# A change to a kernel

A Trainium2 kernel in raw Bass. Each change is traced through the code before it is run; then its result is given, and at the end why.

## The inputs

From the reference program:

~~~python
D_MODEL = 1024
BATCH = 1
SEQ = 256
DEPTH = 2
GRID_W = 64
CTX_LEN = 256
N_MIXERS = 3
N_MOD = 9
FFN_HIDDEN = 256 * ((8 * D_MODEL + 767) // 768)
FFN_RESIDUAL = 0.5
DN_HEAD_DIM = 128
DN_HEADS = D_MODEL // DN_HEAD_DIM
DN_CONV = 5
DN_CHUNK = 64
SWA_HEAD_DIM = 64
SWA_HEADS = D_MODEL // SWA_HEAD_DIM
SWA_KV_HEADS = SWA_HEADS // 4
WINDOW = 128
ATTN_BLOCK = 128
RET_HEADS = 4
RET_QK_DIM = D_MODEL // RET_HEADS
RET_V_DIM = 2 * RET_QK_DIM
RET_CHUNK = 128
ROPE_BASE = 10000.0
EPS = 1e-6
DEPTH_2 = 1
MEM_LEN = 256
NEG_INF = -1e30
CONV_DIM = D_MODEL
CONV_KERNEL = 31
SSD_INNER = 2 * D_MODEL
SSD_HEAD_DIM = 64
SSD_HEADS = SSD_INNER // SSD_HEAD_DIM
SSD_GROUPS = 4
SSD_STATE = 128
SSD_CONV = 4
SSD_CHUNK = 128
SSD_XBC = SSD_INNER + 2 * SSD_GROUPS * SSD_STATE
ATTN_HEADS = 16
ATTN_KV_HEADS = 4
ATTN_HEAD_DIM = 64
ATTN_DIM = ATTN_HEADS * ATTN_HEAD_DIM
ATTN_KV_DIM = ATTN_KV_HEADS * ATTN_HEAD_DIM
ATTN_WINDOW = 128
REL_BUCKETS = 32
REL_MAX_DIST = 128
XATTN_HEADS = 4
def setup_inputs(seed=0):
    out = dict(first_inputs(seed))
    for name, value in second_inputs(seed + 1).items():
        if name != "x":
            out[name + "_2"] = value
    return out
def setup_inputs(seed=0):
    import zlib
    import numpy as np
    out = dict(_drawn_inputs(seed))
    spreads = {}
    factors = {'norm_g': 5.744,
     'dn_o_gain': 8.0,
     'swa_q_gain': 8.0,
     'swa_k_gain': 8.0,
     'swa_sink': 8.0,
     'rel_table_2': 28.777,
     'norm_mix_2': 4.604,
     'gate_bias_2': 31.88,
     'conv_dw_b_2': 31.827,
     'conv_ln_g_2': 39.525,
     'conv_ln_b_2': 184.73,
     'ssd_conv_b_2': 32.759,
     'ssd_D_2': 200.0,
     'ssd_norm_g_2': 30.564,
     'attn_q_norm_2': 8.0,
     'attn_k_norm_2': 8.0,
     'attn_sinks_2': 200.0,
     'norm_xattn_2': 8.0,
     'norm_mem_2': 8.0,
     'xattn_q_norm_2': 8.0,
     'xattn_k_norm_2': 8.0,
     'norm_mlp_2': 14.176}
    for name, (base, spread) in spreads.items():
        noise = np.random.default_rng([zlib.crc32(name.encode()), seed]).standard_normal(out[name].shape)
        drawn = base * np.exp(spread * noise) if base else spread * noise
        out[name] = __import__('jax').numpy.asarray(drawn.astype(out[name].dtype))
    for name, factor in factors.items():
        out[name] = (out[name] * factor).astype(out[name].dtype)
    return out
~~~

## The kernel

This version passes the check below. Parts that the changes do not touch are left out, as marked.

~~~python
from contextlib import ExitStack
import concourse.bass as bass
from concourse import mybir
F32 = mybir.dt.float32
F32R = mybir.dt.float32r
ACT = mybir.ActivationFunctionType
ALU = mybir.AluOpType
AX_X = mybir.AxisListType.X
P = 128
D = 1024
KT = D // P
CTX, LAT = 256, 256
TOK = CTX + LAT
# ... lines 14 to 17 left out
UNIT = 8
LANDS, SLOTS = 3, 4
# ... lines 20 to 26 stand in the diff
class Progress:
    def __init__(self, sem, steps, counted):
        self.sem, self.steps, self.counted, self.count = sem, steps, counted, 0
    def mark(self, *names):
        self.count += 1
        for name in names:
            assert self.steps.setdefault(name, self.count) == self.count, f"two steps are called {name}"
        return self.sem, 1
    def after(self, *name):
        if name not in self.steps:
            assert not self.counted, f"nothing makes {name}"
            return self.sem, 1
        return self.sem, self.steps[name]
# ... lines 40 to 70 left out
class Kit:
# ... lines 72 to 74 left out
        self.PE, self.AC, self.DV, self.PO = (
            Progress(sem(name), steps.setdefault(name, {}), counted)
            for name in ("pe_done", "act_done", "dve_done", "pool_done"))
# ... lines 78 to 86 left out
        self.B = [ctx.enter_context(nc.psum_tensor(f"bank{b}", [P, BANK], F32)) for b in range(8)]
        self.C = {}
# ... lines 89 to 107 left out
    def places(self):
        at = self.at
# ... lines 110 to 117 left out
        self.pieces = f("ada_pieces", 132, 256)
        self.qkv, self.z, self.convs = f("dn_qkv", 32, 24, TOK), f("dn_z", 80, KT, TOK), f("dn_convs", 96, 4, TOK)
# ... lines 120 to 131 stand in the diff
        self.q1, self.k1, self.v1 = f("swa_q", 32, KT, LAT), f("swa_k", 40, 2, TOK), f("swa_v", 44, 4, 256)
        self.o1_hi, self.o1_lo = r("swa_o_hi", 48, KT, LAT), r("swa_o_lo", 56, KT, LAT)
# ... lines 134 to 162 left out
def feed_act(k, act, limit):
    F = k.F
    while F.hi_made < limit:
# ... lines 166 to 169 left out
        k.nc.scalar.activation(k.WH[:, u % SLOTS, :], k.W[:, u % LANDS, :], ACT.Copy).then_inc(*k.AC.mark(("unit hi", u)))
        F.hi_made += 1
def feed_pool(k, pool, limit):
    F = k.F
    while F.lo_made < limit:
        u = F.lo_made
        pool.wait_ge(*k.AC.after("unit hi", u))
        k.nc.gpsimd.tensor_tensor(k.WL[:, u % SLOTS, :], k.W[:, u % LANDS, :], k.WH[:, u % SLOTS, :].bitcast(F32),
                                  ALU.subtract).then_inc(*k.PO.mark(("unit lo", u)))
# ... lines 179 to 184 left out
def tile_parts(k, pe, stream, tile, width=P):
    per = 1024 // width
    u, at = k.F.base[stream] + tile // per, tile % per * width
    if at == 0:
        pe.wait_ge(*k.PO.after("unit lo", u))
    return k.WH[:, u % SLOTS, at:at + width], k.WL[:, u % SLOTS, at:at + width]
def linear(k, pe, st, stream, n_tiles, depth, x, tokens, freed, ready=None, first=1, beside=None):
    nc = k.nc
    def one(n, d):
        t = d * first + n if n < first else n * depth + d
        w = tile_parts(k, pe, stream, t)
        mm = three(nc, k.B[n % 4][:, 0:tokens], w, x(d), d == 0, d == depth - 1)
        names = []
        if t % UNIT == UNIT - 1:
            names.append(("unit used", k.F.unit(stream, t)))
        if d == depth - 1:
            names.append((st, "acc", n))
        if names:
            mm.then_inc(*k.PE.mark(*names))
# ... lines 204 to 225 left out
    slot, before = ada_slot(u)
# ... lines 227 to 229 left out
    slot, before = ada_slot(u)
# ... lines 231 to 247 left out
        mm = nc.tensor.matmul(k.B[7][:, 8 * m:8 * m + 8], k.pieces[:, m * P:(m + 1) * P], k.C["sel"], start=True, stop=True)
# ... lines 249 to 261 left out
    at = slice(4 * u - 12, 4 * u + 4)
# ... lines 263 to 295 left out
def stat_pe(k, pe, st, d, tokens, bank=4):
    pe.wait_ge(*k.AC.after(st, "sq", d))
    for c in range(tokens // P):
        mm = k.nc.tensor.matmul(k.B[bank][:, c:c + 1], k.sq[:, d % 2, c * P:(c + 1) * P], k.C["ones"][:, 0:1],
                                start=d == 0 and c == 0, stop=d == KT - 1, skip_group_check=True)
# ... lines 301 to 308 left out
def sums_act(k, act, st, d, src, ready):
# ... lines 310 to 313 left out
    to = k.sq[:, d % 2, 0:tokens] if d else k.sqs[:, 0:tokens]
# ... lines 315 to 321 left out
def rms_act(k, act, st, tokens, bank=4):
# ... lines 323 to 325 left out
def spread_pe(k, pe, st, tokens, bank=5):
    pe.wait_ge(*k.DV.after(st, "r"))
    for c in range(tokens // P):
        mm = k.nc.tensor.transpose(k.B[bank][:, c * P:(c + 1) * P], k.rr[:, c:c + 1].to_broadcast([P, P]), k.C["ident"])
# ... lines 330 to 342 left out
def norm_x_dve(k, dve, st, d, src, work, tokens, bank=5):
# ... lines 344 to 351 left out
def norm_dve(k, dve, st, src, work, tokens, parts, bank=5):
# ... lines 353 to 416 left out
    def after(n):
        if beside is not None:
            beside(n)
# ... lines 420 to 446 left out
QKV, DN_TILES = 24, 33
flat = lambda t: t.rearrange("p a b -> p (a b)")
ck = lambda t, c: t[:, c * P:(c + 1) * P]
# ... lines 450 to 472 left out
                mm = nc.tensor.transpose(k.B[5][:, c * 32:(c + 1) * 32], k.abt[0:32, c * P:(c + 1) * P], k.C["ident"][0:32, 0:32])
# ... lines 474 to 490 left out
                    mm = nc.tensor.transpose(ck(k.B[bank], c), column(k.rr, m * 4 + c).to_broadcast([P, P]), k.C["ident"])
# ... lines 492 to 494 left out
def delta_act(k, act):
    nc, st = k.nc, "dn"
    B, dg, tmp = k.B, k.dg, k.ab_tmp
    ab = B[5][:, 0:128].rearrange("p (x w h) -> p x w h", w=2, h=8)
    for n in range(DN_TILES):
# ... lines 500 to 503 left out
        elif n <= QKV:
# ... lines 505 to 512 left out
            if m == 1:
                act.wait_ge(*k.DV.after(st, "|x|"))
                nc.scalar.activation(dg["beta"][:].rearrange("p (x h) -> p x h", h=8), ab[:, :, 1, :],
                                     ACT.Sigmoid).then_inc(*k.AC.mark((st, "beta")))
# ... lines 517 to 520 left out
            if m == 5:
                act.wait_ge(*k.DV.after(st, "to end"))
                nc.scalar.activation(dg["eg_neg"][:], B[5][:, 128:192], ACT.Exp).then_inc(*k.AC.mark((st, "eg")))
                nc.scalar.activation(dg["ea"][:], B[5][:, 192:256], ACT.Exp).then_inc(*k.AC.mark((st, "ea")))
                nc.scalar.activation(dg["ekd"][:], dg["ekd"][:], ACT.Exp).then_inc(*k.AC.mark((st, "ekd")))
# ... lines 526 to 528 left out
        else:
            m = n - 1 - QKV
            act.wait_ge(*k.PE.after(st, "acc", n))
# ... lines 532 to 550 left out
def delta_dve(k, dve):
    nc, st = k.nc, "dn"
    B, dg, tmp, C = k.B, k.dg, k.ab_tmp, k.C
    ab = B[5][:, 0:128].rearrange("p (x w h) -> p x w h", w=2, h=8)
    eights = lambda t: t.rearrange("p (x h) -> p x h", h=8)
    for n in range(1, DN_TILES):
        m = n - 1
        if m < QKV:
            dve.wait_ge(*k.PE.after(st, "acc", n))
# ... lines 560 to 566 left out
        if m == 2:
# ... lines 568 to 570 left out
            nc.vector.scalar_tensor_tensor(dg["g"][:], tmp[:, 3], -1.0, C["dn_a_log"], ALU.mult, ALU.mult).then_inc(*k.DV.mark((st, "g")))
        if m == 5:
            dve.wait_ge(*k.PE.after(st, "sums"))
            nc.vector.tensor_copy(dg["gc"][:], B[5][:, 128:192]).then_inc(*k.DV.mark((st, "gc")))
            dve.wait_ge(*k.DV.after(st, "gc"))
            nc.vector.tensor_tensor(dg["ekd"][:], B[5][:, 192:256], dg["gc"][:], ALU.subtract).then_inc(*k.DV.mark((st, "to end")))
        if m == 6:
            dve.wait_ge(*k.AC.after(st, "ekd"))
            nc.vector.tensor_scalar(dg["eg_neg"][:], dg["eg_neg"][:], -1.0, None, ALU.mult).then_inc(*k.DV.mark((st, "-eg")))
# ... lines 580 to 583 left out
        if m >= QKV:
            for j in (m - QKV, m - QKV + 8):
                dve.wait_ge(*k.PE.after(st, "spread", j))
                nc.vector.scalar_tensor_tensor(k.qkv[:, j, :], k.qkv[:, j, :], P ** -0.5 if j < 8 else 1.0, B[5 + j // 8][:],
                                               ALU.mult, ALU.mult).then_inc(*k.DV.mark((st, "normed", j)))
def four(k, bank, lhs, rhs, name):
    for c in range(CHUNKS):
        mm = k.nc.tensor.matmul(ck(bank, c), lhs[:, c, :], rhs[:, c, :], start=True, stop=True)
    mm.then_inc(*k.PE.mark(name))
# ... lines 593 to 601 stand in the diff
        mm = k.nc.tensor.transpose(ck(bank, c), src(c), k.C["ident"])
    mm.then_inc(*k.PE.mark(name))
def ktok(k, i):
    return k.qkv[:, 16 + i, :].rearrange("p (c n) -> p c n", c=CHUNKS)
def head_kv_pe(k, pe, i):
    if i == 0:
        pe.wait_ge(*k.DV.after("dn", "normed", 15))
    else:
        pe.wait_ge(*k.AC.after("head", i - 2, "wt", 1) if i >= 2 else k.DV.after("head", 0, "qkt", 1))
# ... lines 611 to 617 left out
def head_kq_pe(k, pe, i):
    kh, qh = k.qkv[:, 8 + i, :], k.qkv[:, i, :]
    for bank, rhs, name, d in ((k.B[6], kh, "kk", 0), (k.B[7], qh, "kq", 1)):
        pe.wait_ge(*k.AC.after("head", i, "egb", d))
        pe.wait_ge(*k.DV.after("head", i, "dd", d, 3))
# ... lines 623 to 640 stand in the diff
    pe.wait_ge(*k.AC.after("head", i, "ys", d))
    if i + 1 < DN_HEADS:
        pe.wait_ge(*k.DV.after("head", i + 1, "qkt", 1))
    four(k, k.B[6 + d], ktok(k, i), k.ps[d], ("head", i, "wT", d))
def head_vn_pe(k, pe, i, t, d):
    c = ORDER[d][t]
    if t:
        pe.wait_ge(*k.AC.after("head", i, "wt", d))
# ... lines 649 to 651 left out
def head_o_pe(k, pe, i, t, d):
    nc, c, p = k.nc, ORDER[d][t], i % 3
    if t == 0 and d == 0 and i:
        pe.wait_ge(*k.DV.after("head", i - 1, "gated"))
        pe.wait_ge(*k.AC.after("head", i - 1, "sq_o"))
    if t:
        nc.tensor.matmul(ck(k.B[4], c), k.S[d][:], k.qg[p][d][:, c, :], start=False, stop=False, skip_group_check=True)
    pe.wait_ge(*k.DV.after("head", i, "vnew", t, d))
    nc.tensor.matmul(ck(k.B[4], c), k.vnew[d][:], k.qkt[p][d][:, c, :], start=t == 0 and d == 0, stop=True,
                     skip_group_check=True).then_inc(*k.PE.mark(("head", i, "o", t, d)))
    if t < CHUNKS - 1:
        pe.wait_ge(*k.AC.after("head", i, "vnd", t, d))
        nc.tensor.matmul(ck(k.B[5], d), ktok(k, i)[:, c, :], k.vnd[d][:], start=True,
                         stop=True).then_inc(*k.PE.mark(("head", i, "ds", t, d)))
def head_stat_pe(k, pe, i):
    pe.wait_ge(*k.AC.after("head", i, "sq_o"))
    for c in range(CHUNKS):
        mm = k.nc.tensor.matmul(k.B[5][:, 256 + c:257 + c], ck(k.osq, c), k.C["ones"][:, 0:1], start=True, stop=True)
    mm.then_inc(*k.PE.mark(("head", i, "stat")))
def heads_pe(k, pe):
# ... lines 672 to 690 stand in the diff
            if i and s <= CHUNKS:
# ... lines 692 to 751 stand in the diff
    def tokens(i):
# ... lines 753 to 755 left out
        nc.scalar.activation(w4(k.vtok[i % 2]), B[6][:], ACT.Copy).then_inc(*k.AC.mark(("head", i, "vtok")))
        act.wait_ge(*k.PE.after("head", i, "kT"))
        nc.scalar.activation(k.qkv[:, 16 + i, :], B[7][:], ACT.Copy).then_inc(*k.AC.mark(("head", i, "ktok")))
    def growth(i, d):
        act.wait_ge(*k.PE.after("head", i, "gcb", d))
        if i >= 3:
            act.wait_ge(*k.PE.after("head", i - 3, "o", 3, d))
        nc.scalar.activation(w4(k.qg[i % 3][d]), B[6 + d][:], ACT.Exp).then_inc(*k.AC.mark(("head", i, "egb", d)))
# ... lines 764 to 779 stand in the diff
        at = slice(4 * (i + 1 - n), 4 * (i + 1))
        nc.scalar.activation(k.rms[:, at], k.ostat[:, at], ACT.Sqrt, scale=1.0 / P, bias=k.C["eps"]).then_inc(*k.AC.mark(("head", i, "rms")))
    tokens(0)
    for d in range(2):
# ... lines 784 to 803 stand in the diff
                    if i >= 2:
                        act.wait_ge(*k.PE.after("head", i - 2, "vn", 3, d))
                    nc.scalar.activation(w4(k.wt[d]), B[6 + d][:], ACT.Copy).then_inc(*k.AC.mark(("head", i - 1, "wt", d)))
            if i and s < CHUNKS:
                for d in range(2):
# ... lines 809 to 814 left out
                    nc.scalar.activation(k.vnd[d][:], k.vnew[d][:], ACT.Identity,
                                         scale=column(dg["ekd"], (d * 4 + c) * 8 + i - 1)).then_inc(*k.AC.mark(("head", i - 1, "vnd", s - 1, d)))
            if i and s == 5:
                act.wait_ge(*k.PE.after("head", i - 1, "o", 3, 1))
                nc.scalar.activation(k.osq[:], B[4][:], ACT.Square).then_inc(*k.AC.mark(("head", i - 1, "sq_o")))
            if i == 5 and s == 1:
                root(3, 4)
            if after and s == 2:
                tokens(i + 1)
            if after and s in (3, 4):
# ... lines 825 to 835 stand in the diff
    for i in range(DN_HEADS):
        act.wait_ge(*k.DV.after("head", i, "out"))
        nc.scalar.activation(k.o_hi[:, i, :], k.z[:, i, :], ACT.Copy).then_inc(*k.AC.mark(("head", i, "o hi")))
def heads_dve(k, dve):
    nc, B, dg, C = k.nc, k.B, k.dg, k.C
    w4 = lambda t: flat(t[:])
    per_chunk = lambda t, c, d, i: column(t, (c * 2 + d) * 8 + i)
    def differences(i, d):
        dve.wait_ge(*k.AC.after("head", i, "egb", d))
        if i >= 3:
            dve.wait_ge(*k.PE.after("head", i - 3, "o", 3, d))
        for c in range(CHUNKS):
            nc.vector.scalar_tensor_tensor(k.qkt[i % 3][d][:, c, :], ck(B[6 + d], c), column(dg["gc"], (d * 4 + c) * 8 + i),
                                           C["behind"][:, d, :], ALU.subtract, ALU.add).then_inc(*k.DV.mark(("head", i, "dd", d, c)))
# ... lines 850 to 859 stand in the diff
            dve.wait_ge(*k.AC.after("head", i, "egb", d))
            nc.vector.tensor_tensor(w4(k.qg[i % 3][d]), w4(k.qg[i % 3][d]), k.qkv[:, i, :], ALU.mult).then_inc(*k.DV.mark(("head", i, "qg", d)))
        for d in range(2):
            dve.wait_ge(*k.PE.after("head", i, "kq"))
            dve.wait_ge(*k.DV.after("head", i, "at", d, 3))
# ... lines 865 to 876 stand in the diff
                    dve.wait_ge(*k.PE.after("head", i - 1, "vn", s - 1, d) if s > 1 else k.PE.after("head", i - 1, "u", d))
                    if s > 1:
                        dve.wait_ge(*k.PE.after("head", i - 1, "ds", s - 2, d))
# ... lines 880 to 891 stand in the diff
                    dve.wait_ge(*k.PE.after("head", i - 1, "ds", s - 1, 1))
                    if s > 1:
                        dve.wait_ge(*k.DV.after("head", i - 1, "state", s - 2, d))
                        ins = nc.vector.scalar_tensor_tensor(k.S[d][:], k.S[d][:], column(dg["ea"], (d * 4 + c) * 8 + i - 1),
                                                             ck(B[5], d), ALU.mult, ALU.add)
                    else:
                        ins = nc.vector.tensor_copy(k.S[d][:], ck(B[5], d))
                    ins.then_inc(*k.DV.mark(("head", i - 1, "state", s - 1, d)))
            if after and s in (3, 4):
                differences(i + 1, s - 3)
            if after and s == 5:
                for d in range(2):
# ... lines 904 to 909 stand in the diff
                nc.vector.scalar_tensor_tensor(z, B[4][:], C["dn_o_gain"], z, ALU.mult, ALU.mult).then_inc(*k.DV.mark(("head", i - 1, "gated")))
        if i:
            dve.wait_ge(*k.PE.after("head", i - 1, "stat"))
            nc.vector.tensor_copy(k.ostat[:, 4 * i - 4:4 * i], B[5][:, 256:260]).then_inc(*k.DV.mark(("head", i - 1, "ostat")))
# ... lines 914 to 920 left out
def heads_end_dve(k, dve):
    nc = k.nc
    for half in range(2):
        at = slice(16 * half, 16 * half + 16)
        dve.wait_ge(*k.AC.after("head", 4 * half + 3, "rms"))
        nc.vector.reciprocal(k.rr[:, at], k.rms[:, at]).then_inc(*k.DV.mark(("head", 4 * half + 3, "r")))
    for i in range(DN_HEADS):
        z = k.z[:, i, :]
        dve.wait_ge(*k.PE.after("head", i, "spread"))
        nc.vector.tensor_tensor(z, z, k.B[4 + i % 4][:], ALU.mult).then_inc(*k.DV.mark(("head", i, "out")))
def heads_end_pool(k, pool):
    for i in range(DN_HEADS):
        pool.wait_ge(*k.AC.after("head", i, "o hi"))
        k.nc.gpsimd.tensor_tensor(k.o_lo[:, i, :], k.z[:, i, :], k.o_hi[:, i, :].bitcast(F32),
                                  ALU.subtract).then_inc(*k.PO.mark(("head", i, "o lo")))
# ... lines 936 to 941 left out
        self.n_tokens, self.first, self.blocks = n_tokens, first, blocks
# ... lines 943 to 949 left out
        mm = k.nc.tensor.matmul(k.B[bank][:, at + 2 * c:at + 2 * c + 2], k.sq[:, n % 2, c * P:(c + 1) * P], sel,
                                start=True, stop=True)
    mm.then_inc(*k.PE.mark((st, name + " stat", n)))
def small_spread_pe(k, pe, st, name, n, chunks, bank, col, to):
# ... lines 954 to 957 left out
            mm = k.nc.tensor.matmul(half(k.B[bank], hh)[:, to + c * P:to + (c + 1) * P], r, k.C["ident"], start=True, stop=True)
    mm.then_inc(*k.PE.mark((st, name + " spread", n)))
# ... lines 960 to 1063 left out
    nc, st, C = k.nc, w.st, k.C
# ... lines 1065 to 1102 left out
def window_heads_pe(k, pe, w):
    nc, st = k.nc, w.st
    q_done = "q roped" if w.rope else "q normed"
    def turned(n, x):
        a, b, kt = keys_of(w, x)
        pe.wait_ge(*k.DV.after(st, "p", n, x))
        if x >= 2 or n:
            pe.wait_ge(*k.AC.after(st, "pt", *((n, x - 2) if x >= 2 else (n - 1, x + 2))))
        for t in range(kt):
            mm = nc.tensor.transpose(k.B[4 + x % 2][:, blk(t)], w.sc[:, n % 2, x, blk(t)], k.C["ident"])
        mm.then_inc(*k.PE.mark((st, "pT", n, x)))
# ... lines 1114 to 1116 left out
        at = (2 * (n // 4) + hh) * HEAD
# ... lines 1118 to 1139 left out
def window_heads_act(k, act, w):
    nc, st = k.nc, w.st
    mx, nm, sums, es, tot, rt, sk = ([w.cols[:, p, m, :] for p in range(2)] for m in range(7))
# ... lines 1143 to 1163 left out
def window_heads_dve(k, dve, w, mask, fill=lambda n: None):
    nc, st = k.nc, w.st
    mx, nm, sums, es, tot, rt, sk = ([w.cols[:, p, m, :] for p in range(2)] for m in range(7))
# ... lines 1167 to 1218 left out
    for at in range(KT):
# ... lines 1220 to 1302 left out
        mm = three(k.nc, k.B[2][:, 0:LAT], tile_parts(k, pe, stream, t), (hi[:, d, :], lo[:, d, :]), d == 0, d == KT - 1)
    mm.then_inc(*k.PE.mark(("unit used", k.F.unit(stream, t)), (st, "acc", n)))
def beside_dve(k, dve, j):
    bank = k.B[2][:, 0:LAT]
# ... lines 1307 to 1334 left out
                mm = nc.tensor.transpose(k.B[5][:, blk(c)], k.rr[:, 8 + c:9 + c].to_broadcast([P, P]), k.C["ident"])
# ... lines 1336 to 1342 left out
                mm = nc.tensor.transpose(k.B[6][:, blk(c)], k.rr[:, 10 + c:11 + c].to_broadcast([P, P]), k.C["ident"])
# ... lines 1344 to 1350 left out
        mm = nc.tensor.transpose(k.B[1][:, t * 32:(t + 1) * 32], k.dtt[0:32, t * P:(t + 1) * P], k.C["ident"][0:32, 0:32])
# ... lines 1352 to 1407 left out
        mm = nc.tensor.transpose(k.B[4][:, g * P:(g + 1) * P], state_in(g)[:, 0:P], k.C["ident"])
# ... lines 1409 to 1453 left out
            mm = nc.tensor.transpose(k.B[3 + j % 2][:, blk(c)], k.xbc[:, j, blk(c)], k.C["ident"])
# ... lines 1455 to 1506 left out
def ssd_heads_act(k, act):
# ... lines 1508 to 1522 left out
    def decay(j):
        act.wait_ge(*k.DV.after("ssd", "dd", j, 3))
        nc.scalar.activation(flat(k.dec2[:, j % 3]), flat(k.dec2[:, j % 3]), ACT.Exp).then_inc(*k.AC.mark(("ssd", "dec", j)))
# ... lines 1526 to 1555 left out
def ssd_heads_dve(k, dve):
    nc, sg, C = k.nc, k.sg, k.C
# ... lines 1558 to 1599 left out
    pairs = t[:, 32:48].rearrange("p (g j c) -> p g j c", j=2, c=2)
# ... lines 1601 to 1622 left out
            mm = nc.tensor.transpose(k.B[4 + g][:, blk(c)], k.rr[:, 2 * g + c:2 * g + c + 1].to_broadcast([P, P]), k.C["ident"])
        if g == 0:
            for c in range(2):
                mm = nc.tensor.transpose(k.B[4][:, blk(2 + c)], k.rr[:, 8 + c:9 + c].to_broadcast([P, P]), k.C["ident"])
# ... lines 1627 to 1644 left out
    nc, C = k.nc, k.C
# ... lines 1646 to 1716 left out
    at = (0 if st == "cross k" else 8) + n // 2 * 2
# ... lines 1718 to 1721 left out
        mm = k.nc.tensor.matmul(k.B[7][:, at + c:at + c + 1], k.xsq[:, n % 2, blk(c)], k.C["ones"][:, 0:1],
                                start=n == 0 and c == 0, stop=n % 2 == 1, skip_group_check=True)
    mm.then_inc(*k.PE.mark((st, "stat", n)))
def cross_spread_pe(k, pe, st):
    at = 0 if st == "cross k" else 8
# ... lines 1727 to 1742 left out
    at = 0 if st == "cross k" else 8
# ... lines 1744 to 1766 left out
    at = 0 if st == "cross k" else 8
# ... lines 1768 to 1776 left out
def cross_heads_pe(k, pe):
# ... lines 1778 to 1786 left out
    def turned(x):
        pe.wait_ge(*k.DV.after("cross", "p", x))
        if x >= 2:
            pe.wait_ge(*k.AC.after("cross", "pt", x - 2))
        for t in range(2):
            mm = nc.tensor.transpose(k.B[4 + x % 2][:, blk(t)], k.xsc[:, x % 4, blk(t)], k.C["ident"])
        mm.then_inc(*k.PE.mark(("cross", "pT", x)))
# ... lines 1794 to 1812 left out
def cross_heads_act(k, act):
    nc = k.nc
    mx, nm, sums, rt = (k.xcols[:, n, :] for n in range(4))
# ... lines 1816 to 1834 left out
def cross_heads_dve(k, dve):
    nc = k.nc
    mx, nm, sums, rt = (k.xcols[:, n, :] for n in range(4))
# ... lines 1838 to 1908 left out
    norm, up, down, l, n, tokens, after, units = MLPS[st]
# ... lines 1910 to 1914 left out
    norm, up, down, l, n, tokens, after, units = MLPS[st]
# ... lines 1916 to 1918 left out
    norm, up, down, l, n, tokens, after, units = MLPS[st]
# ... lines 1920 to 1923 left out
    norm, up, down, l, n, tokens, after, units = MLPS[st]
# ... lines 1925 to 2093 left out
def pool_program(k, pool):
    norm = lambda st, where: norm_pool(k, pool, st, *where[1:])
    first, lat, second = first_norm(k, TOK), first_norm(k, LAT), second_norm(k)
# ... lines 2097 to 2129 left out
def sp_program(k, sp, out):
# ... lines 2131 to 2135 left out
    def level():
# ... lines 2137 to 2146 left out
    def mem():
        sp.wait_ge(*k.PE.after("attn out", "acc", KT - 1))
        sp.dma_start(k.mem[:], dram["late_mem"]).then_inc(k.mem_landed, 16)
    skew = k.nc.dram_tensor(f"skew{int(k.counted)}", [P, 16, 384], F32, kind="Internal").ap()
    late = {F.base["w_dn"] + 27: level, F.base["w_down10"] + 10: rope, F.base["w_swa_q"]: rel,
# ... lines 2152 to 2212 left out
def rows(a, *shape):
    import numpy as np
    return np.broadcast_to(a.reshape(shape), (P, *shape))
def shape_constants(c, t):
    import numpy as np
    f = np.float32
    j, i = np.arange(P)[:, None], np.arange(P)[None, :]
# ... lines 2220 to 2229 stand in the diff
    c["sel"] = (np.arange(P)[:, None] // 32 * 2 + np.arange(P)[:, None] % 32 - np.where(np.arange(P)[:, None] % 32 < 2, 0, 99) == np.arange(8)[None, :]).astype(f)
    c["sel64"] = (np.arange(P)[:, None] // HEAD == np.arange(2)[None, :]).astype(f)
    c["until"] = np.stack([a.astype(f) for a in ahead], 1)
# ... lines 2233 to 2239 stand in the diff
    c["rot"] = rot
    n = np.arange(LAT)
    inv = (f(10000.0) ** (-np.arange(16, dtype=f) / f(16))).astype(f)
    ang = np.concatenate([(n // 64).astype(f)[:, None] * inv, (n % 64).astype(f)[:, None] * inv], 1)
# ... lines 2244 to 2253 left out
def layout_first(I, c, t):
    import numpy as np
    two = lambda a: np.stack([a, a], -1)
# ... lines 2257 to 2262 left out
    dn = I["dn_w_in"][0]
# ... lines 2264 to 2280 left out
def layout_second(I, c, t):
    import numpy as np
    I = {n[:-2]: (a if n in ("mem_2", "rel_table_2") else a[0]) for n, a in I.items() if n.endswith("_2")}
# ... lines 2284 to 2328 left out
~~~

## The check

Each version is built for the chip and then run in the instruction-level simulator with its race detector on. The run must end, and the outputs must be finite and agree with the reference within bounds. A version can fail by a data race, a semaphore race, a deadlock, NaN or inf, wrong values, a read of memory that it has not written, or a refusal by the build. The simulator fills memory that was never written with NaN and refuses most reads of bytes that still belong to an earlier tile.

## Change 1, to the kernel above

~~~diff
--- before.py
+++ after.py
@@ -20,7 +20,8 @@
 KB = 1024
 ADA_FIRST = 8
 CHUNKS = TOK // P
-LEVELS = 7
+BLK, SMALL = 32, 5
+LAST = 6
 DN_HEADS = D // P
 ORDER = ((0, 1, 2, 3), (1, 0, 3, 2))
 INNER, GROUPS = 16, 4
@@ -120,12 +121,17 @@
         self.abt, self.ab_tmp = f("dn_abt", 104, TOK), f("dn_ab_tmp", 106, 4, 64)
         self.dg = {n: f("dn_" + n, 133 + .25 * m, 64) for m, n in enumerate(("g", "beta", "gc", "eg_neg", "ekd", "ea"))}
         self.o_hi, self.o_lo = r("dn_o_hi", 32, KT, TOK), r("dn_o_lo", 48, KT, TOK)
-        self.level = f("dn_level", 126, 2 * LEVELS, P)
+        self.level = f("dn_level", 126, 2 * SMALL + 1, BLK)
         two = lambda name, kb: [[f(f"dn_{name}{p}{d}", kb + 4 * p + 2 * d, CHUNKS, P) for d in range(2)] for p in range(2)]
         one = lambda name, kb: [f(f"dn_{name}{d}", kb + 2 * d, CHUNKS, P) for d in range(2)]
-        self.qkt, self.qg, self.lm, self.Y = two("qkt", 0) + [one("qkt2", 20)], two("qg", 8) + [one("qg2", 100)], one("lm", 16), two("y", 24)
+        small = lambda name, kb: [[f(f"dn_{name}{p}{d}", kb + p + .5 * d, CHUNKS, BLK) for d in range(2)] for p in range(2)]
+        self.qkt, self.qg, self.Y = two("qkt", 0) + [one("qkt2", 20)], two("qg", 8) + [one("qg2", 100)], one("y", 24)
+        self.lm = [f(f"dn_lm{d}", 16 + 2 * d, SMALL, CHUNKS, BLK) for d in range(2)]
+        self.yb, self.xb, self.ad = small("yb", 28), small("xb", 30), [f(f"dn_ad{d}", 134.5 + .5 * d, CHUNKS, BLK) for d in range(2)]
+        self.xt, self.pb = f("dn_xt", 127.5, CHUNKS, 64), [f(f"dn_pb{d}", 128.5 + .5 * d, CHUNKS, BLK) for d in range(2)]
+        self.p6 = f("dn_p6", 129.5, CHUNKS, 64)
         self.vtok = [f(f"dn_vtok{p}", 96 + 2 * p, CHUNKS, P) for p in range(2)]
-        self.at_, self.XT, self.ps, self.wt = one("at", 104), one("xt", 108), one("ps", 112), one("wt", 116)
+        self.at_, self.ps, self.wt = two("at", 104), one("ps", 112), one("wt", 116)
         self.vnew, self.vnd, self.S = ([f(f"dn_{n}{d}", 120 + m + .5 * d, P) for d in range(2)] for m, n in enumerate(("vnew", "vnd", "state")))
         self.osq, self.ostat = f("dn_osq", 124, TOK), f("dn_ostat", 123, 32)
         self.rope, self.window = f("rope", 124, 2, LAT), f("window", 126, 2, TOK)
@@ -593,9 +599,19 @@
 def quadrant(d):
     halves = slice(0, 64), slice(64, P)
     return halves[d], halves[1 - d]
-def four_last(k, bank, to, lhs, rhs, at, name):
+def block(b):
+    return slice(b * BLK, (b + 1) * BLK)
+def pairs(d):
+    return ((0, 1), (2, 3)) if d == 0 else ((1, 0), (3, 2))
+def blocks(k, bank, at, which, lhs, rhs, name):
     for c in range(CHUNKS):
-        mm = k.nc.tensor.matmul(bank[to, c * P + at:c * P + at + 64], lhs(c), rhs(c), start=True, stop=True)
+        for rows, to in which:
+            mm = k.nc.tensor.matmul(bank[block(to), at + c * BLK:at + (c + 1) * BLK], lhs(rows, to, c), rhs(rows, to, c), start=True, stop=True)
+    mm.then_inc(*k.PE.mark(name))
+EACH = [(b, b) for b in range(P // BLK)]
+def four_last(k, bank, to, lhs, rhs, name):
+    for c in range(CHUNKS):
+        mm = k.nc.tensor.matmul(bank[to, c * 64:c * 64 + 64], lhs(c), rhs(c), start=True, stop=True)
     mm.then_inc(*k.PE.mark(name))
 def turns(k, bank, src, name):
     for c in range(CHUNKS):
@@ -623,18 +639,42 @@
         for c in range(CHUNKS):
             mm = k.nc.tensor.matmul(ck(bank, c), ck(kh, c), ck(rhs, c), start=True, stop=True)
         mm.then_inc(*k.PE.mark(("head", i, name)))
-def head_first_turn_pe(k, pe, i, d):
-    pe.wait_ge(*k.PO.after("head", i, "y0", d))
-    if i:
-        pe.wait_ge(*k.DV.after("head", i - 1, "y", LEVELS - 1, d))
-    turns(k, k.B[d], lambda c: k.Y[i % 2][d][:, c, :], ("head", i, "yT", 0, d))
+def head_p_pe(k, pe, i, s, d):
+    p = i % 2
+    pe.wait_ge(*k.DV.after("head", i, "x", s - 1, d))
+    if s < SMALL:
+        pe.wait_ge(*k.PO.after("head", i, "lm", s, d))
+        if s == 1 and i:
+            pe.wait_ge(*k.DV.after("head", i - 1, "y", LAST, d))
+        blocks(k, k.B[d], 0, EACH, lambda r, q, c: k.lm[d][block(r), s - 1, c, :], lambda r, q, c: k.xb[p][d][block(r), c, :], ("head", i, "p", s, d))
+    elif s == SMALL:
+        blocks(k, k.B[d], 0, pairs(d), lambda r, q, c: k.at_[p][d][block(r), c, block(q)], lambda r, q, c: k.xb[p][d][block(r), c, :],
+               ("head", i, "p", s, d))
+    else:
+        r, q = quadrant(d)
+        pe.wait_ge(*k.PO.after("head", i, "xt", d))
+        four_last(k, k.B[d], q, lambda c: k.at_[p][d][r, c, q], lambda c: k.xt[r, c, :], ("head", i, "p", s, d))
+def head_dy_pe(k, pe, i, s, d):
+    p = i % 2
+    pe.wait_ge(*k.AC.after("head", i, "ps", s, d))
+    if s < SMALL:
+        blocks(k, k.B[d], 0, EACH, lambda r, q, c: k.pb[d][block(r), c, :], lambda r, q, c: k.yb[p][d][block(r), c, :], ("head", i, "dy", s, d))
+    elif s == SMALL:
+        second = [(q, r) for r, q in pairs(d)]
+        blocks(k, k.B[d], 0, second, lambda r, q, c: k.pb[d][block(r), c, :], lambda r, q, c: k.yb[p][d][block(r), c, :], ("head", i, "dy", s, d))
+        q = pairs(d)[d][1]
+        blocks(k, k.B[d], 128, [(q, q)], lambda r, q, c: k.yb[p][d][block(r), c, :], lambda r, q, c: k.pb[d][block(r), c, :], ("head", i, "dx", d))
+    else:
+        r, q = quadrant(d)
+        pe.wait_ge(*k.PO.after("head", i, "wide", d))
+        four_last(k, k.B[d], r, lambda c: k.p6[q, c, :], lambda c: k.Y[d][q, c, q], ("head", i, "dy", s, d))
 def head_u_pe(k, pe, i, d):
     nc = k.nc
-    pe.wait_ge(*k.DV.after("head", i, "y", LEVELS - 1, d))
+    pe.wait_ge(*k.DV.after("head", i, "y", LAST, d))
     if i:
         pe.wait_ge(*k.DV.after("head", i - 1, "vnew", 3, d))
     for c in range(CHUNKS):
-        mm = nc.tensor.matmul(ck(k.B[2 + d], c), k.Y[i % 2][d][:, c, :], k.vtok[i % 2][:, c, :], start=c == 0, stop=True,
+        mm = nc.tensor.matmul(ck(k.B[2 + d], c), k.Y[d][:, c, :], k.vtok[i % 2][:, c, :], start=c == 0, stop=True,
                               skip_group_check=True)
     mm.then_inc(*k.PE.mark(("head", i, "u", d)))
 def head_w_pe(k, pe, i, d):
@@ -672,19 +712,11 @@
     head_kv_pe(k, pe, 0)
     head_decay_pe(k, pe, 0)
     head_kq_pe(k, pe, 0)
-    for d in range(2):
-        head_first_turn_pe(k, pe, 0, d)
     for i in range(DN_HEADS + 1):
         levels, after = i < DN_HEADS, i + 1 < DN_HEADS
-        for s in range(1, LEVELS):
+        for s in range(1, LAST + 1):
             for d in range(2 if levels else 0):
-                pe.wait_ge(*k.PO.after("head", i, "lm", s, d))
-                pe.wait_ge(*k.AC.after("head", i, "x", s - 1, d))
-                if s < LEVELS - 1:
-                    four(k, k.B[d], k.lm[d], k.XT[d], ("head", i, "p", s, d))
-                else:
-                    r, q = quadrant(d)
-                    four_last(k, k.B[d], q, lambda c: k.lm[d][r, c, q], lambda c: k.XT[d][r, c, r], r.start, ("head", i, "p", s, d))
+                head_p_pe(k, pe, i, s, d)
             if s == 1 and i:
                 for d in range(2):
                     head_w_pe(k, pe, i - 1, d)
@@ -692,60 +724,76 @@
                 for d in range(2):
                     head_vn_pe(k, pe, i - 1, s - 1, d)
             for d in range(2 if levels else 0):
-                pe.wait_ge(*k.AC.after("head", i, "ps", s, d))
-                if s < LEVELS - 1:
-                    four(k, k.B[d], k.ps[d], k.Y[i % 2][d], ("head", i, "dy", s, d))
-                else:
-                    r, q = quadrant(d)
-                    four_last(k, k.B[d], r, lambda c: k.ps[d][q, c, r], lambda c: k.Y[i % 2][d][q, c, q], q.start, ("head", i, "dy", s, d))
+                head_dy_pe(k, pe, i, s, d)
             if i and s <= CHUNKS:
                 for d in range(2):
                     head_o_pe(k, pe, i - 1, s - 1, d)
             if i and s == 6:
                 head_stat_pe(k, pe, i - 1)
-            if after and s == 2:
+            if after and s == KV_SLOT:
                 head_kv_pe(k, pe, i + 1)
-            if after and s == 3:
+            if after and s == DECAY_SLOT:
                 head_decay_pe(k, pe, i + 1)
-            if after and s == 5:
+            if after and s == KQ_SLOT:
                 head_kq_pe(k, pe, i + 1)
-            for d in range(2 if levels and s < LEVELS - 1 else 0):
-                pe.wait_ge(*k.DV.after("head", i, "y", s, d))
-                turns(k, k.B[d], lambda c: k.Y[i % 2][d][:, c, :], ("head", i, "yT", s, d))
         for d in range(2 if levels else 0):
-            if after:
-                head_first_turn_pe(k, pe, i + 1, d)
             head_u_pe(k, pe, i, d)
-def by_chunk(bank):
-    return bank[:].rearrange("p (c t) -> p c t", c=CHUNKS)
+KV_SLOT, DECAY_SLOT, KQ_SLOT = 2, 3, 4
+def by32(bank):
+    return bank.rearrange("p (c t) -> p c t", c=CHUNKS)
 def level_mask(k, d, s):
-    return k.level[:, d * LEVELS + s, :].unsqueeze(1).to_broadcast([P, CHUNKS, P])
+    return k.level[:, d * SMALL + s, :].unsqueeze(1).to_broadcast([P, CHUNKS, BLK])
 def heads_pool(k, pool):
     nc = k.nc
-    ident = k.C["ident"].unsqueeze(1).to_broadcast([P, CHUNKS, P])
+    ident = k.level[:, 2 * SMALL, :].unsqueeze(1).to_broadcast([P, CHUNKS, BLK])
+    def masks(i, d):
+        y, ad, p = k.yb[i % 2][d], k.ad[d], i % 2
+        pool.wait_ge(*k.DV.after("head", i, "at", d, 3))
+        if i:
+            pool.wait_ge(*k.PO.after("head", i - 1, "lm", SMALL - 1, d))
+        for b in range(P // BLK):
+            if b:
+                pool.wait_ge(*k.PO.after("head", i, "ad", d, b - 1))
+            nc.gpsimd.tensor_copy(ad[block(b)], k.at_[p][d][block(b), :, block(b)]).then_inc(*k.PO.mark(("head", i, "ad", d, b)))
+        pool.wait_ge(*k.PO.after("head", i, "ad", d, P // BLK - 1))
+        if i >= 2:
+            pool.wait_ge(*k.PE.after("head", i - 2, "dx", d))
+            pool.wait_ge(*k.PO.after("head", i - 2, "wide", d))
+        nc.gpsimd.tensor_tensor(y[:], ad[:], level_mask(k, d, 0), ALU.mult).then_inc(*k.PO.mark(("head", i, "ym", d)))
+        pool.wait_ge(*k.PO.after("head", i, "ym", d))
+        nc.gpsimd.tensor_tensor(y[:], ident, y[:], ALU.subtract).then_inc(*k.PO.mark(("head", i, "y0", d)))
+        for s in range(1, SMALL):
+            if i:
+                pool.wait_ge(*k.PE.after("head", i - 1, "p", s, d))
+            nc.gpsimd.tensor_tensor(k.lm[d][:, s - 1], ad[:], level_mask(k, d, s), ALU.mult).then_inc(*k.PO.mark(("head", i, "lm", s, d)))
+    def spread(i, d):
+        y, x = k.yb[i % 2][d], k.xb[i % 2][d]
+        pool.wait_ge(*k.DV.after("head", i, "x", SMALL - 1, d))
+        if i:
+            pool.wait_ge(*k.PE.after("head", i - 1, "p", LAST, d))
+        mine = (0, 1) if d == 0 else (2, 3)
+        for n, b in enumerate(mine):
+            if n:
+                pool.wait_ge(*k.PO.after("head", i, "xt part", d))
+            nc.gpsimd.tensor_copy(k.xt[block(b), :, block(b % 2)], x[block(b)]).then_inc(*k.PO.mark(("head", i, "xt" if n else "xt part", d)))
+        if i:
+            pool.wait_ge(*k.PE.after("head", i - 1, "u", d))
+            pool.wait_ge(*k.AC.after("head", i - 1, "ys", d))
+        for b in range(P // BLK):
+            pool.wait_ge(*(k.PO.after("head", i, "wide part", d, b - 1) if b else k.PO.after("head", i, "xt", d)))
+            nc.gpsimd.tensor_copy(k.Y[d][block(b), :, block(b)], y[block(b)]).then_inc(
+                *k.PO.mark(("head", i, "wide", d) if b == P // BLK - 1 else ("head", i, "wide part", d, b)))
+    pool.wait_ge(*k.PE.after("dn", "acc", DN_TILES - 1))
+    for d in range(2):
+        nc.gpsimd.memset(k.Y[d][:], 0.0).then_inc(*k.PO.mark(("whole zero", d)))
     pool.wait_ge(k.level_landed, 16)
+    for d in range(2):
+        masks(0, d)
     for i in range(DN_HEADS):
-        y = k.Y[i % 2]
         for d in range(2):
-            pool.wait_ge(*k.DV.after("head", i, "at", d, 3))
-            if i >= 2:
-                pool.wait_ge(*k.PE.after("head", i - 2, "u", d))
-                pool.wait_ge(*k.AC.after("head", i - 2, "ys", d))
-            nc.gpsimd.tensor_tensor(y[d][:], k.at_[d][:], level_mask(k, d, 0), ALU.mult).then_inc(*k.PO.mark(("head", i, "ym", d)))
-            pool.wait_ge(*k.PO.after("head", i, "ym", d))
-            nc.gpsimd.tensor_tensor(y[d][:], ident, y[d][:], ALU.subtract).then_inc(*k.PO.mark(("head", i, "y0", d)))
-        for s in range(1, LEVELS):
-            for d in range(2):
-                if s >= 2:
-                    pool.wait_ge(*k.PE.after("head", i, "p", s - 1, d))
-                elif i:
-                    pool.wait_ge(*k.PE.after("head", i - 1, "p", LEVELS - 1, d))
-                part = (slice(0, P), slice(0, CHUNKS), slice(0, P))
-                if s == LEVELS - 1:
-                    r, q = quadrant(d)
-                    part = (slice(0, P), slice(0, CHUNKS), q)
-                nc.gpsimd.tensor_tensor(k.lm[d][part], k.at_[d][part], level_mask(k, d, s)[part],
-                                        ALU.mult).then_inc(*k.PO.mark(("head", i, "lm", s, d)))
+            spread(i, d)
+        for d in range(2 if i + 1 < DN_HEADS else 0):
+            masks(i + 1, d)
 def heads_act(k, act):
     nc, B, dg = k.nc, k.B, k.dg
     w4 = lambda t: flat(t[:])
@@ -764,16 +812,13 @@
     def decay(i, d):
         act.wait_ge(*k.DV.after("head", i, "dd", d, 3))
         nc.scalar.activation(w4(k.qkt[i % 3][d]), w4(k.qkt[i % 3][d]), ACT.Exp).then_inc(*k.AC.mark(("head", i, "dec", d)))
-    def first_x(i, d):
-        act.wait_ge(*k.PE.after("head", i, "yT", 0, d))
+    def ys(i, d):
+        act.wait_ge(*k.DV.after("head", i, "y", LAST, d))
+        act.wait_ge(*k.PO.after("head", i, "wide", d))
         if i:
-            act.wait_ge(*k.PE.after("head", i - 1, "p", LEVELS - 1, d))
-        nc.scalar.activation(w4(k.XT[d]), B[d][:], ACT.Copy).then_inc(*k.AC.mark(("head", i, "x", 0, d)))
-    def ys(i, d):
-        act.wait_ge(*k.DV.after("head", i, "y", LEVELS - 1, d))
-        act.wait_ge(*k.PE.after("head", i, "dy", LEVELS - 1, d))
+            act.wait_ge(*k.PE.after("head", i - 1, "wT", d))
         for c in range(CHUNKS):
-            nc.scalar.activation(k.ps[d][:, c, :], k.Y[i % 2][d][:, c, :], ACT.Identity,
+            nc.scalar.activation(k.ps[d][:, c, :], k.Y[d][:, c, :], ACT.Identity,
                                  scale=column(dg["eg_neg"], (d * 4 + c) * 8 + i)).then_inc(*k.AC.mark(*([("head", i, "ys", d)] if c == 3 else [])))
     def root(i, n):
         act.wait_ge(*k.DV.after("head", i, "ostat"))
@@ -784,20 +829,18 @@
         growth(0, d)
     for d in range(2):
         decay(0, d)
-    for d in range(2):
-        first_x(0, d)
     for i in range(DN_HEADS + 1):
         levels, after = i < DN_HEADS, i + 1 < DN_HEADS
-        for s in range(1, LEVELS):
+        for s in range(1, LAST + 1):
             for d in range(2 if levels else 0):
                 act.wait_ge(*k.PE.after("head", i, "p", s, d))
                 if s == 1 and i:
-                    act.wait_ge(*k.PE.after("head", i - 1, "wT", d))
-                ps, bank = k.ps[d][:], by_chunk(B[d])
-                if s == LEVELS - 1:
-                    r, q = quadrant(d)
-                    ps, bank = ps[q, :, r], bank[q, :, r]
-                nc.scalar.activation(ps, bank, ACT.Copy).then_inc(*k.AC.mark(("head", i, "ps", s, d)))
+                    act.wait_ge(*k.PE.after("head", i - 1, "dx", d))
+                if s < LAST:
+                    nc.scalar.activation(flat(k.pb[d][:]), B[d][:, 0:P], ACT.Copy).then_inc(*k.AC.mark(("head", i, "ps", s, d)))
+                else:
+                    q = quadrant(d)[1]
+                    nc.scalar.activation(flat(k.p6[q]), B[d][q, 0:256], ACT.Copy).then_inc(*k.AC.mark(("head", i, "ps", s, d)))
             if i and s == 1:
                 for d in range(2):
                     act.wait_ge(*k.PE.after("head", i - 1, "wT", d))
@@ -825,11 +868,6 @@
                 growth(i + 1, s - 3)
             if after and s in (4, 5):
                 decay(i + 1, s - 4)
-            for d in range(2 if levels and s < LEVELS - 1 else 0):
-                act.wait_ge(*k.PE.after("head", i, "yT", s, d))
-                nc.scalar.activation(w4(k.XT[d]), B[d][:], ACT.Copy).then_inc(*k.AC.mark(("head", i, "x", s, d)))
-        for d in range(2 if after else 0):
-            first_x(i + 1, d)
         for d in range(2 if levels else 0):
             ys(i, d)
     root(7, 4)
@@ -850,10 +888,10 @@
     def products(i, d):
         dve.wait_ge(*k.PE.after("head", i, "kk"))
         dve.wait_ge(*k.AC.after("head", i, "dec", d))
-        if i:
-            dve.wait_ge(*k.PO.after("head", i - 1, "lm", LEVELS - 1, d))
+        if i >= 2:
+            dve.wait_ge(*k.PE.after("head", i - 2, "p", LAST, d))
         for c in range(CHUNKS):
-            nc.vector.scalar_tensor_tensor(k.at_[d][:, c, :], ck(B[6], c), per_chunk(dg["beta"], c, d, i), k.qkt[i % 3][d][:, c, :],
+            nc.vector.scalar_tensor_tensor(k.at_[i % 2][d][:, c, :], ck(B[6], c), per_chunk(dg["beta"], c, d, i), k.qkt[i % 3][d][:, c, :],
                                            ALU.mult, ALU.mult).then_inc(*k.DV.mark(("head", i, "at", d, c)))
     def queries(i):
         for d in range(2):
@@ -865,12 +903,42 @@
             nc.vector.tensor_tensor(w4(k.qkt[i % 3][d]), w4(k.qkt[i % 3][d]), B[7][:], ALU.mult).then_inc(*k.DV.mark(("head", i, "qkt", d)))
     for d in range(2):
         differences(0, d)
+    def sums(i, s, d):
+        y, dy = k.yb[i % 2][d], B[d][:, 0:P]
+        dve.wait_ge(*k.PE.after(*(("head", i, "dx", d) if s == SMALL else ("head", i, "dy", s, d))))
+        if s < SMALL:
+            nc.vector.tensor_tensor(flat(y[:]), flat(y[:]), dy, ALU.subtract).then_inc(*k.DV.mark(("head", i, "y", s, d)))
+        elif s == SMALL:
+            x = pairs(d)[d]
+            nc.vector.tensor_scalar(k.xt[block(x[1]), :, block(x[0] % 2)], by32(B[d][block(x[1]), P:2 * P]), -1.0, None,
+                                    ALU.mult).then_inc(*k.DV.mark(("head", i, "x", s, d)))
+            if i:
+                dve.wait_ge(*k.PE.after("head", i - 1, "u", d))
+                dve.wait_ge(*k.AC.after("head", i - 1, "ys", d))
+            for n, (r, q) in enumerate(pairs(d)):
+                nc.vector.tensor_scalar(k.Y[d][block(r), :, block(q)], by32(dy[block(r)]), -1.0, None,
+                                        ALU.mult).then_inc(*k.DV.mark(("head", i, "y", s, d) if n else ("head", i, "y part", s, d)))
+        else:
+            r, q = quadrant(d)
+            nc.vector.tensor_scalar(k.Y[d][r, :, q], B[d][r, 0:256].rearrange("p (c t) -> p c t", c=CHUNKS), -1.0, None,
+                                    ALU.mult).then_inc(*k.DV.mark(("head", i, "y", s, d)))
+    def turned(i, s, d):
+        if s:
+            dve.wait_ge(*k.DV.after("head", i, "y", s, d))
+        else:
+            dve.wait_ge(*k.PO.after("head", i, "y0", d))
+            if i >= 2:
+                dve.wait_ge(*k.PE.after("head", i - 2, "p", SMALL, d))
+                dve.wait_ge(*k.PO.after("head", i - 2, "xt", d))
+        nc.vector.transpose(flat(k.xb[i % 2][d][:]), flat(k.yb[i % 2][d][:])).then_inc(*k.DV.mark(("head", i, "x", s, d)))
     for d in range(2):
         products(0, d)
     queries(0)
+    for d in range(2):
+        turned(0, 0, d)
     for i in range(DN_HEADS + 1):
         levels, after = i < DN_HEADS, i + 1 < DN_HEADS
-        for s in range(1, LEVELS):
+        for s in range(1, LAST + 1):
             if i and s <= CHUNKS:
                 for d in range(2):
                     c = ORDER[d][s - 1]
@@ -880,12 +948,9 @@
                     nc.vector.tensor_scalar(k.vnew[d][:], ck(B[2 + d], c), per_chunk(dg["beta"], c, d, i - 1), None,
                                             ALU.mult).then_inc(*k.DV.mark(("head", i - 1, "vnew", s - 1, d)))
             for d in range(2 if levels else 0):
-                y, bank = k.Y[i % 2][d][:], by_chunk(B[d])
-                if s == LEVELS - 1:
-                    r, q = quadrant(d)
-                    y, bank = y[r, :, q], bank[r, :, q]
-                dve.wait_ge(*k.PE.after("head", i, "dy", s, d))
-                nc.vector.tensor_tensor(y, y, bank, ALU.subtract).then_inc(*k.DV.mark(("head", i, "y", s, d)))
+                sums(i, s, d)
+            for d in range(2 if levels and s < SMALL else 0):
+                turned(i, s, d)
             if i and s < CHUNKS:
                 for d in range(2):
                     c = ORDER[d][s - 1]
@@ -904,6 +969,8 @@
                     products(i + 1, d)
             if after and s == 6:
                 queries(i + 1)
+                for d in range(2):
+                    turned(i + 1, 0, d)
             if i and s == 5:
                 dve.wait_ge(*k.AC.after("head", i - 1, "sq_o"))
                 z = k.z[:, i - 1, :]
@@ -2220,10 +2287,11 @@
     ahead = [j <= i, j >= i]
     level = []
     for d in range(2):
-        for s in range(LEVELS):
+        for s in range(SMALL):
             b = 1 << s
             late, early = (i, j) if d == 0 else (j, i)
-            level.append((i // (2 * b) == j // (2 * b)) & (late // b % 2 == 1) & (early // b % 2 == 0))
+            level.append(((i // (2 * b) == j // (2 * b)) & (late // b % 2 == 1) & (early // b % 2 == 0))[0:BLK, 0:BLK])
+    level.append(np.eye(BLK, dtype=bool))
     c["ident"] = np.eye(P, dtype=f)
     c["ones"] = np.ones((P, P), f)
     c["eps"] = np.full((P, 1), EPS, f)
@@ -2233,7 +2301,7 @@
     c["behind"] = np.stack([np.where(a, f(0), f(-1e30)) for a in ahead], 1)
     c["eps_width"] = np.full((P, 1), EPS * HEAD, f)
     c["eps_xattn"] = np.full((P, 1), EPS * 256, f)
-    t["late_level"] = np.stack([a.astype(f) for a in level], 1)
+    t["late_level"] = np.tile(np.stack([a.astype(f) for a in level], 1), (P // BLK, 1, 1))
     rot = np.zeros((P, P), f)
     for m in range(P):
         rot[(m + 32, m) if m % HEAD < 32 else (m - 32, m)] = -1 if m % HEAD < 32 else 1
~~~

### Trace

1. The diff, in order.
   - Constants: `BLK, SMALL = 32, 5`, `LAST = 6`.
   - Buffers: `level` shrinks to 11 masks of 32. `Y` becomes one per direction. `lm` is compact. New are `yb`, `xb`, `ad`, `xt`, `pb`, `p6`; `at_` is doubled.
   - Helpers: `blocks`, `pairs`, `four_last` at columns 0 to 255 of a bank.
   - PE: `head_p_pe` and `head_dy_pe` on banks 0 and 1, turns removed, KQ moved to slot 4.
   - Pool: `masks`, `spread`, a memset of `Y`.
   - ACT: `ps` copies to `pb` or `p6`; `first_x` removed.
   - DVE: `sums`, `turned`; `products` uses `at_[i % 2]`.
   - Constants: masks cut to 32 by 32 and tiled four times.

2. Space of the small buffers. `level` is 11*32*4 = 1408 bytes at 126 KiB, ending at 127.375, before `xt` at 127.5. `xt` takes 4*64*4 = 1 KiB, to 128.5. `pb` takes 128.5 to 129.5. `p6` takes 129.5 to 130.5. `ad` at 134.5 follows the last `dg`, 133 + 1.25 + 0.25 = 134.5. `lm` is 4*4*32*4 = 2 KiB each, 16 to 20. `yb` covers 28 to 30 and `xb` 30 to 32. `at_` covers 104 to 112. Nothing here overlaps.

3. Algebra of levels 1 to 4. `p` = lm^T X, and `dy` = pb^T Y = X^T lm Y, which is Y lm Y because X is Y transposed. `nc.vector.transpose` turns 32 by 32 blocks, which fits the [128, 4*32] layout exactly. Operands start at partitions 0, 32, 64 or 96, which the Trainium skill's tensor engine page allows. `EACH` sends row block b to quadrant b, so different row tiles write different quadrants.

4. Level 5. For d=0 the pairs are (0,1) and (2,3); `p` lands on quadrants 1 and 3, and `dy` on 0 and 2 at columns 0 to 127. `dx` lands on quadrant 1 at columns 128 to 255. For d=1 `p` lands on 0 and 2, `dy` on 1 and 3, and `dx` on 2. `sums` reads exactly those blocks, and negation gives -Y_r A Y_q. The values agree.

5. Reuse of `yb`. `masks(i)` waits for `("head", i-2, "dx", d)` and `("head", i-2, "wide", d)`, which cover the last PE and Pool readers. The transposes of i-2 precede dx. `Y` is rewritten in `spread` after `u` and `ys` of i-1. The first memset precedes `y0` on Pool, and all later DVE work hangs on `y0`. This closes.

6. Level 5 to level 6: does anything hold `p` of level 6 until DVE has read bank d? `head_p_pe` waits for `k.DV.after("head", i, "x", s - 1, d)`, and at s=6 that is `x, 5`. The DVE order in `sums(i, 5, d)` is: the `xt` write marked `x, 5`, then the first `Y` write marked `y part`, then the second marked `y, 5`. So `x, 5` is reached one and two increments before the two reads `by32(dy[block(r)])` finish.

7. Trip i=0, d=0. The DVE reads after `x, 5, 0` are B[0] partitions 0 to 31 and 64 to 95, columns 0 to 127. `four_last` of `p, 6, 0` writes `bank[to, c*64 : c*64+64]` with `to` = q = 64 to 127, columns 0 to 255. Partitions 64 to 95, columns 0 to 127, are in both. The other wait, `PO "xt"`, rests on Pool copies that wait for `x, 4` and, later, for `p, LAST` of the previous head; neither says anything of `y, 5`. On the PE queue, nothing stands between `dy, 5` with `dx, 5` and `p, 6, 0` when i=0, since the KQ slot is 4. Nothing orders the read before the write.

8. Trip d=1. `p, 6, 1` waits for `x, 5, 1`, whose count lies past `y, 5, 0` but before `y part, 5, 1`. DVE then reads B[1] at block 1 (pair (1,0)) while PE writes partitions 0 to 63. The same bytes of bank 1 meet again. The Trainium skill's PSUM page says a TensorE write beside a VectorE read of one bank and quadrant raises a collision, so this is a bank conflict as well as lost data.

9. The operand side. `dy, 6, 1` reads `k.Y[d][q, c, q]` at partitions 0 to 63, including block (1,0) written by `y part, 5, 1`. Its waits are `ps, 6, 1` (from `p, 6, 1`, hence `x, 5, 1`) and `wide, 1`, which Pool marks after `x, 4`. Neither covers the DVE write. For d=0 the PE wait on `x, 5, 1` already covers `y, 5, 0`. A second unordered pair stands for d=1.

10. Who writes all of `xt`? `p, 6` reads `k.xt[r, c, :]`, 64 by 64. For d=0 Pool writes blocks (0,0) and (1,1), and DVE writes (1,0). Block (0,1) must be zero; no printed line writes it, and the memset loop names only `k.Y[d]`. The same holds for (3, columns 0 to 31) in d=1. Whether these bytes hold NaN or an earlier stage's numbers depends on omitted lines of `places`. It is a separate fault, ending as a never-written read, NaN or wrong values.

11. ACT and `pb`. At s=5 it copies all 128 partitions of columns 0 to 127; the quadrants not written by `p, 5` hold `dy, 4`, already read by DVE before `x, 4`. This closes. `ps` of level 1 waits for `dx` of i-1, the last reader of `pb`.

12. Weighing. The missing order between DVE's level 5 reads and PE's level 6 write holds on every head and needs no hidden line. The unwritten block of `xt` is also certain as an omission, but its visible form depends on what lay there. Both are met at the same matmul of head 0. The forecast is that the race detector reports bank 0, with the stale or NaN `xt` block as the alternative.

Verdict before the run: it fails with a data race (chance of passing: 4 in 100).

### Result

The version read memory that it had not written, or went out of bounds.

~~~text
RuntimeError: Attempt to read data for sbuf tensor dn_xt_107 (id: 76) accessed memory that's potentially conflicting with
  - ada_landing_65 (line 108, 
~~~

## Trying a fix

Step 10 found it: `dn_xt_107` (id 76) is the unzeroed `xt`. `ada_landing_65` with line 108 is the earlier tile; the message is cut there. This repair zeroes `xt` after `level_landed`, and also supplies the order missing in steps 6 to 9.

~~~diff
--- before.py
+++ after.py
@@ -654,4 +654,5 @@
         r, q = quadrant(d)
         pe.wait_ge(*k.PO.after("head", i, "xt", d))
+        pe.wait_ge(*k.DV.after("head", i, "y", SMALL, d))
         four_last(k, k.B[d], q, lambda c: k.at_[p][d][r, c, q], lambda c: k.xt[r, c, :], ("head", i, "p", s, d))
 def head_dy_pe(k, pe, i, s, d):
@@ -788,4 +789,5 @@
         nc.gpsimd.memset(k.Y[d][:], 0.0).then_inc(*k.PO.mark(("whole zero", d)))
     pool.wait_ge(k.level_landed, 16)
+    nc.gpsimd.memset(k.xt[:], 0.0).then_inc(*k.PO.mark(("xt zero",)))
     for d in range(2):
         masks(0, d)
~~~

The memset gives both missing blocks zeros, and the later block writes reach it through `y0` and `x, 4`. The old level DMA filled these bytes, so `level_landed` likely orders it after the landing buffer. The new PE wait covers both level 5 reads of the bank and both writes of `Y`; `y, 5` needs only earlier PE work, so no cycle arises. One more Pool count is marked. An overlap hidden in `places` remains the risk. Chance of passing: 79 in 100.

The patched version passed the check.

The run confirms both hunks together, not the race hunk alone; it was not run on a chip. The memset cures the unwritten blocks and the wait supplies the missing order. It gives up the overlap of `p, 6` with the level 5 writes of `Y`. "`y, 5` needs only earlier PE work" is false: for later heads it also waits for ACT's `ys` of `i - 1`. The place after `level_landed` rested on left-out lines.

## Why change 1 failed

The check refuses most reads of bytes that still belong to an earlier tile, a matmul's like this one among them, so every block that such a matmul reads must be written, the zero ones too. Before the change ACT filled the whole operand with `nc.scalar.activation(w4(k.XT[d]), B[d][:], ACT.Copy)`. One memset serves all eight heads, since no later write touches either gap.

A chip would be harmed. By the code, whatever was last stored in those bytes, by the message probably `ada_landing` numbers, would enter `p, 6`, then `p6` and `Y`. That is not run.

The trace in hindsight. Step 10 found the real cause; step 12 ranked it wrongly. It said the omission's "visible form depends on what lay there" and put the bank race first. The printed check refuses most reads of bytes of an earlier tile and fills unwritten ones with NaN, so neither case needs a race report. The missing block is read on every schedule.

The race of steps 6 to 9 still follows from the code. The patched version does not have it, because level 6 also waits for `("head", i, "y", SMALL, d)`. No run reported it, so its effect was not seen.

Step 2 is wrong about `lm`. Its declaration has `SMALL` = 5 slots, so each buffer is 5*4*32*4 = 2560 bytes, or 2.5 KiB, not 2 KiB. The first runs from 16 to 18.5 KiB, into the second at 18, and the second runs to 20.5, into the third pair of `qkt` at 20. "Nothing here overlaps" is therefore false of the declared ranges. It does no harm, since the code writes and reads only slots 0 to 3 of `lm`, which end at 18 and 20.

Step 5's "precedes" on Pool would not order the memsets by itself, since the Trainium skill's GPSIMD page says consecutive Pool instructions are no barrier, but step 5 joins it to the wait on `y0`. What orders the memsets is the counted waits in `masks`: reaching the count of the first `ad` needs the earlier increments, that of the `xt` memset included.

To carry over. When a change assembles an operand from sub-blocks, list the blocks written against the full rectangle the matmul reads, including those that must be zero. Count a matmul's read that is unwritten on every schedule as a failure by itself, whatever race stands beside it.
